# A change to a kernel

A Trainium2 kernel in Tile for eight cores. Each change is traced through the code before it is run; then its result is given, and at the end why.

## The inputs

From the reference program:

~~~python
D_MODEL = 1024
BATCH = 1
SEQ = 256
DEPTH = 2
GRID_W = 64
CTX_LEN = 256
CHUNK = 32
EPS = 1e-6
LB_FLOOR = 1e-30
MIX_WIDTH = D_MODEL
GLA_HEADS = 4
GLA_WIDTH = MIX_WIDTH // 2
GLA_DV = GLA_WIDTH // GLA_HEADS
GLA_DK = GLA_DV // 2
GLA_QK = GLA_HEADS * GLA_DK
GLA_GATE_RANK = 16
GLA_GATE_NORM = 16.0
HGRN_HEADS = 4
HGRN_WIDTH = MIX_WIDTH - GLA_WIDTH
HGRN_DV = HGRN_WIDTH // HGRN_HEADS
HGRN_DK = 128
HGRN_QK = HGRN_HEADS * HGRN_DK
IN_SPLITS = (GLA_QK, GLA_QK, GLA_WIDTH, GLA_WIDTH, GLA_GATE_RANK, GLA_GATE_RANK,
             HGRN_QK, HGRN_QK, HGRN_QK, HGRN_WIDTH, HGRN_WIDTH)
IN_WIDTH = sum(IN_SPLITS)
D_FF = 256 * math.ceil(8 * D_MODEL / 3 / 256)
N_EXPERTS = 8
TOP_K = 2
D_EXPERT = 7 * D_MODEL // 2
N_DENSE = (DEPTH + 1) // 2
N_MOE = DEPTH // 2
kernel_name = "hybrid_gla_hgrn2_moe_diffusion_block"
_drawn_inputs = setup_float32
def setup_float32(seed: int = 0) -> dict:
    key = jax.random.key(0)
    ks = jax.random.split(key, 24)
    nrm = lambda k, shape, s: jax.random.normal(k, shape, jnp.float32) * s
    D = D_MODEL
    return {
        "x": nrm(ks[0], (BATCH, SEQ, D), 1.0),
        "c": nrm(ks[1], (BATCH, D), 1.0),
        "ctx": nrm(ks[2], (BATCH, CTX_LEN, D), 1.0),
        "c_ctx": nrm(ks[3], (D,), 1.0),
        "w_mod": nrm(ks[4], (DEPTH, D, 6 * D), 0.5 * D ** -0.5),
        "b_mod": nrm(ks[5], (DEPTH, 6 * D), 0.01),
        "norm1_g": 1.0 + nrm(ks[6], (DEPTH, D), 0.05),
        "norm2_g": 1.0 + nrm(ks[7], (DEPTH, D), 0.05),
        "w_in": nrm(ks[8], (DEPTH, D, IN_WIDTH), D ** -0.5),
        "gla_gate_w2": nrm(ks[9], (DEPTH, 2, GLA_GATE_RANK, GLA_QK), GLA_GATE_RANK ** -0.5),
        "gla_gate_b": nrm(ks[10], (DEPTH, 2, GLA_QK), 0.1),
        "gla_norm_g": 1.0 + nrm(ks[11], (DEPTH, GLA_DV), 0.05),
        "hgrn_norm_g": 1.0 + nrm(ks[12], (DEPTH, HGRN_DV), 0.05),
        "hgrn_lb": 1.0 + nrm(ks[13], (DEPTH, 2, HGRN_QK), 0.1),
        "w_out": nrm(ks[14], (DEPTH, MIX_WIDTH, D), MIX_WIDTH ** -0.5),
        "ffn_w1": nrm(ks[15], (N_DENSE, D, D_FF), D ** -0.5),
        "ffn_w3": nrm(ks[16], (N_DENSE, D, D_FF), D ** -0.5),
        "ffn_w2": nrm(ks[17], (N_DENSE, D_FF, D), D_FF ** -0.5),
        "moe_router": nrm(ks[18], (N_MOE, D, N_EXPERTS), D ** -0.5),
        "moe_w1": nrm(ks[19], (N_MOE, N_EXPERTS, D, D_EXPERT), D ** -0.5),
        "moe_w3": nrm(ks[20], (N_MOE, N_EXPERTS, D, D_EXPERT), D ** -0.5),
        "moe_w2": nrm(ks[21], (N_MOE, N_EXPERTS, D_EXPERT, D), D_EXPERT ** -0.5),
        "final_norm_g": 1.0 + nrm(ks[22], (D,), 0.05),
    }
def setup_float32(seed=0):
    import zlib
    import numpy as np
    out = dict(_drawn_inputs(seed))
    spreads = {}
    factors = {'gla_gate_b': 5.952, 'gla_norm_g': 3.845, 'hgrn_norm_g': 4.35, 'hgrn_lb': 8.0}
    for name, (base, spread) in spreads.items():
        noise = np.random.default_rng([zlib.crc32(name.encode()), seed]).standard_normal(out[name].shape)
        drawn = base * np.exp(spread * noise) if base else spread * noise
        out[name] = __import__('jax').numpy.asarray(drawn.astype(out[name].dtype))
    for name, factor in factors.items():
        out[name] = (out[name] * factor).astype(out[name].dtype)
    return out
def setup_inputs():
    return {k: jnp.asarray(v).astype(jnp.bfloat16) for k, v in setup_float32(0).items()}
~~~

## The kernel

This version passes the check below. Parts that the changes do not touch are left out, as marked.

~~~python
import numpy as np
import ml_dtypes
import concourse.bass as bass
from concourse import mybir
F32 = mybir.dt.float32
BF = mybir.dt.bfloat16
I32 = mybir.dt.int32
U32 = mybir.dt.uint32
I16 = mybir.dt.int16
AF = mybir.ActivationFunctionType
OP = mybir.AluOpType
ALL8 = ("core_a", "core_b", "hbm")
# ... lines 13 to 28 left out
def _tap(nc, name, ap):
    pass
def _core_table():
    t = np.zeros((8, 128, 16), np.float32)
    for c in range(8):
# ... lines 34 to 36 left out
        if gla:
            r0 = 64 * (c % 2)
# ... lines 39 to 47 left out
def kernel(tc, ins, outs):
    nc = tc.nc
    out = outs[0]
    pid = nc.partition_id()
    V, T, GP = nc.vector, nc.tensor, nc.gpsimd
    class _Pinned:
        def __getattr__(self, name):
            f = getattr(nc.scalar, name)
            return lambda *a, **k: tc.keep_in_program_order(f(*a, **k))
    S = _Pinned()
    table = lambda name: S.preload_act_table_set(name)
    LNEXP, SIGM, SILU = "natural_log_exp_and_others", "sigmoid_and_others", "silu_and_others"
    SYNC = mybir.DependencyInfo(mybir.DependencyClass.Sync, mybir.DependencyReason.DATA)
    def dma(out, in_, after=None):
        d = nc.sync.dma_start(out, in_)
        if after is not None:
            tc.add_manual_dep(d.ins, after.ins.name, SYNC, reason="load order")
# ... lines 65 to 71 stand in the diff
    msk = np.stack([same & (i >= j), same & (i <= j)], 1).astype(np.int16)
    d_mask = nc.inline_tensor(msk, name="c_mask")
    d_iota = nc.inline_tensor(np.tile(np.arange(256, dtype=np.float32), (128, 1)), name="c_iota")
    tri = np.zeros((128, 2, 128), np.float32)
    tri[:, 0] = np.triu(np.ones((128, 128)), 1)
    tri[:, 1] = 1
    d_tri = nc.inline_tensor(tri.astype(ml_dtypes.bfloat16), name="c_tri")
    offs = {}
    gl = pid // 4
    h4 = pid % 4
# ... lines 82 to 90 left out
    es = ExitStack()
    with es:
        cst = es.enter_context(tc.sbuf_pool(name="cst", bufs=1))
        wp = es.enter_context(tc.sbuf_pool(name="wp", bufs=1))
        ap_ = es.enter_context(tc.sbuf_pool(name="act", bufs=1))
        ps = es.enter_context(tc.psum_pool(name="ps", bufs=8))
        def psum(shape, dt=F32, name="ps"):
            return ps.tile(shape, dt, name=name, tag="ps")
        def load_win(l, gates=(None,) * 6):
            w = [wp.tile([128, 3, 8, 128], BF, name="win", tag=f"win{z}") for z in range(2)]
            src = ins["w_in"][l].rearrange("(k p) c -> p k c", p=128)
# ... lines 102 to 110 left out
        def fold_gate(ws):
            w, wr, w2 = ws
            pt = psum([32, 8, 128], BF, name="pwr")
# ... lines 114 to 117 left out
            for d in range(2):
                V.tensor_scalar(w[0][:, d], w[0][:, d], mH, None, OP.mult)
                for k4 in range(2):
                    pc = psum([128, 4, 128], name="pcomp")
                    for k in range(4):
                        T.matmul(pc[:, k, :], wrt[:, 4 * k4 + k, :], w2[:, d * 128:d * 128 + 128], start=True, stop=True)
                    dst = w[0][:, d, 4 * k4:4 * k4 + 4, :]
                    V.scalar_tensor_tensor(dst, pc[:], mG, dst, OP.mult, OP.add)
            return w
        def load_mod(l, after=None):
            w = [wp.tile([128, 4, 768], BF, name="wmod", tag=f"wmod{z}") for z in range(2)]
            for z in range(2):
                dma(w[z][:], ins["w_mod"][l].rearrange("(k p) c -> p k c", p=128)[:, 4 * z:4 * z + 4, :], after)
            return w
        def load_wout(l, after):
            w = [wp.tile([128, 4, 1024], BF, name="wout", tag=f"wout{z}") for z in range(2)]
            for z in range(2):
                dma(w[z][:], ins["w_out"][l].rearrange("(k p) c -> p k c", p=128)[:, 4 * z:4 * z + 4, :], after)
            return w
        ld = nc.scalar.dma_start
        cT = cst.tile([128, 2, 8], BF, name="cT")
        ld(cT[:, 0, :], ins["c"][0].rearrange("(k p) -> p k", p=128))
        ld(cT[:, 1, :], ins["c_ctx"][:].rearrange("(k p) -> p k", p=128))
        wm0 = load_mod(0)
        vec = cst.tile([72, 128], BF, name="vec")
        ld(vec[48:60, :], ins["b_mod"][:].rearrange("l (k n) -> (l k) n", n=128))
# ... lines 144 to 155 stand in the diff
        cgp, cgn, clo, chi = (core[:, n:n + 1] for n in range(4, 8))
        ones = cst.tile([128, 128], BF, name="ones")
        GP.memset(ones[:], 1.0)
        epsT = cst.tile([128, 1], F32, name="epsT")
        V.memset(epsT[:], 1e-6)
        negC = cst.tile([128, 1], F32, name="negC")
        V.memset(negC[:], -C50)
        scb = cst.tile([128, 8, 2], BF, name="scb")
# ... lines 164 to 197 stand in the diff
            sc_v = []
            for l in range(2):
                t = cst.tile([128, 6, 2], F32, name=f"scv{l}")
                if l == 0:
                    V.memset(t[:, 0, :], P50)
                    V.memset(t[:, 1, :], 1e-30 * P50)
                    V.tensor_copy(t[:, 2, :], mH.to_broadcast([128, 2]))
                else:
                    V.tensor_scalar(t[:, 2, :], lb1[:], -1.0, 1.0, OP.mult, OP.add)
                    V.tensor_scalar(t[:, 2, :], t[:, 2, :], mH, None, OP.mult)
                    V.tensor_scalar(t[:, 0, :], t[:, 2, :], mG, P50, OP.add, OP.mult)
                    V.tensor_scalar(t[:, 1, :], lb1[:], mH, 1e-30, OP.mult, OP.max)
                    V.tensor_scalar(t[:, 1, :], t[:, 1, :], P50, None, OP.mult)
                V.tensor_scalar(t[:, 3, :], t[:, 2, :], -1.0, None, OP.mult)
                V.tensor_scalar(t[:, 4, :], vt[:, 64 + 2 * l:66 + 2 * l], mG, None, OP.mult)
                V.tensor_scalar(t[:, 5, :], t[:, 4, :], BIG, None, OP.add)
                sc_v.append(t)
            ng = cst.tile([128, 2], F32, name="ng")
            V.tensor_scalar(ng[:], vt[:, 68:70], mG, None, OP.mult)
            V.scalar_tensor_tensor(ng[:], vt[:, 70:72], mH, ng[:], OP.mult, OP.add)
            return sc_v, ng
        def collectives(pairs, shared_in=False, **kw):
            with tc.collective(replica_groups=G8, shared_outs=[o for o, _ in pairs],
                               shared_ins=[i for _, i in pairs] if shared_in else [], sems=len(pairs)) as cc:
                incs = [cc.remote_dma_broadcast_einops(o, i, remote_sem=sem, **kw) for sem, (o, i) in zip(cc.sems, pairs)]
                for sem, inc, (o, i) in zip(cc.sems, incs, pairs):
                    cc.wait_inc(sem, inc, acquire=[o], acquire_for_writing=[i] if shared_in else [])
# ... lines 225 to 230 stand in the diff
                for k in range(8):
                    T.matmul(pm[:, n, :], w[k // 4][:, k % 4, n * 128:n * 128 + 128], scb[:, k, :], start=(k == 0), stop=(k == 7))
            m = cst.tile([128, 6, 2], F32, name=f"mown{l}")
            mark["mod"] = V.tensor_tensor(m[:], pm[:], vt[:, 48 + 6 * l:54 + 6 * l].unsqueeze(2).to_broadcast([128, 6, 2]), OP.add)
            ma = cst.tile([128, 8, 12], F32, name=f"mall{l}")
            collective(ma[:], m[:].rearrange("p a b -> p (a b)"), repeat="R p f -> S p R f")
            mv = ma[:].rearrange("p r f -> p (r f)").rearrange("p (j k s) -> p j k s", j=6, k=8)
            A = []
            for q, base in ((1, 0), (4, 16)):
                a = cst.tile([128, 8, 2], F32, name=f"A{l}_{q}")
                gn = vt[:, base + 8 * l:base + 8 * l + 8].unsqueeze(2).to_broadcast([128, 8, 2])
# ... lines 242 to 290 stand in the diff
        for d in range(2):
            s = cst.tile([128, 4, 128], BF, name=f"scz{d}")
            GP.memset(s[:], 0.0)
            scz.append(s)
        Gb = []
        for d in range(2):
            g = cst.tile([128, 513], F32, name=f"Gb{d}")
            V.memset(g[:, 0:1], 0.0)
            Gb.append(g)
        def mixer(l, hA, w, after_select, between):
# ... lines 301 to 312 stand in the diff
            blocks = ("zf", "zb", "q", "g", "k")
            def project(part, bs):
                for b in bs:
                    n = blocks.index(b)
                    if last and part == 0 and b in "qg":
                        continue
                    for k in range(8):
                        T.matmul(p[b][:, 256 * part:256 * part + 256], w[n // 3][:, n % 3, k, :], hs[:, k, 256 * part:256 * part + 256],
                                 start=(k == 0), stop=(k == 7))
            def project_v(part):
                for t in range(2):
                    for k in range(8):
                        T.matmul(pv[:, 2 * part + t, :], hs[:, k, 256 * part + t * 128:256 * part + t * 128 + 128], w[1][:, 2, k, :],
# ... lines 326 to 336 left out
            qs = slice(256, 512) if last else slice(0, 512)
            table(SIGM)
            sig = []
            for d, b in enumerate(("zf", "zb")):
                s = ap_.tile([128, 512], F32, name="sig", tag=f"sig{d}")
                S.activation(s[:], p[b][:], AF.Sigmoid, bias=sv[:, 4, d:d + 1])
                sig.append(s)
            sq = ap_.tile([128, 512], F32, name="sgq", tag="sgq")
            S.activation(sq[:, qs], p["q"][:, qs], AF.Sigmoid)
            table(LNEXP)
            qh = ap_.tile([128, 512], BF, name="qh", tag="qh")
            GP.tensor_scalar(sq[:, qs], sq[:, qs], mH, qsG, OP.mult, OP.add)
            V.tensor_tensor(qh[:, qs], p["q"][:, qs], sq[:, qs], OP.mult)
            qt, kt, af, Ls, Ds, kds, qas = [], [], [], [], [], [], []
            for d, b in enumerate(("zf", "zb")):
                L = ap_.tile([128, 512], F32, name="L", tag=f"L{d}")
                S.activation(L[:], sig[d][:], AF.Ln, scale=sv[:, 0, d:d + 1], bias=sv[:, 1, d:d + 1])
                Ls.append(L)
            kc = ap_.tile([128, 512], BF, name="kc", tag="kcb")
# ... lines 356 to 363 left out
            lat = slice(32 * c0, 512)
            Es = []
            for d, b in enumerate(("zf", "zb")):
                L = Ls[d]
# ... lines 368 to 402 left out
            for d in range(2):
                Df = Ds[d][:].rearrange("p c j -> p (c j)")
                Ep = ap_.tile([128, 512], BF, name="Ep", tag=f"Ep{d}")
# ... lines 406 to 410 left out
                k_ = ap_.tile([128, 512], BF, name="kt", tag=f"kt{d}")
# ... lines 412 to 442 left out
            sg = ap_.tile([128, 512], F32, name="sgg", tag="sgg")
# ... lines 444 to 456 left out
            P = [{}, {}]
            U = [None, None]
            if last:
                pS = psum([128, 2, 128], name="pS")
                for d in range(2):
                    for t in range(2):
                        T.matmul(pS[:, d, :], ktk[d][:, t, :], vb[:, t, :], start=(t == 0), stop=(t == 1))
                    U[d] = ap_.tile([128, 128], BF, name="U", tag=f"U{d}", bufs=4)
                    V.tensor_copy(U[d][:], pS[:, d, :])
            for s in range(n_s):
                for d in range(2):
                    c = order[d][s]
                    t = c // 4
                    if t not in P[d] and s < n_s - 1:
                        pp = psum([128, 4, 128], name="P")
                        T.matmul(pp[:], ktk[d][:, t, :], vblk[:, t], start=True, stop=True)
                        P[d] = {t: pp}
                    if U[d] is not None:
                        T.matmul(oT[:, 32 * c:32 * c + 32], U[d][:], qas[d][:, c, :], start=False, stop=(s == n_s - 1 and d == 1), skip_group_check=True)
                    if s == n_s - 1:
                        continue
                    pc = P[d][t][:, c % 4, :]
                    un = ap_.tile([128, 128], BF, name="U", tag=f"U{d}", bufs=4)
                    if U[d] is None:
                        V.tensor_copy(un[:], pc)
                    else:
                        V.scalar_tensor_tensor(un[:], U[d][:], af[d][:, c:c + 1], pc, OP.mult, OP.add)
                    U[d] = un
            between()
# ... lines 486 to 494 stand in the diff
            V.tensor_tensor(uH[:], oT[:, 256:512], ggH[:], OP.mult)
            if not last:
                uc = ap_.tile([128, 256], BF, name="uc", tag="uc")
                V.tensor_tensor(uc[:], oT[:, 0:256], gg[:, 0:256], OP.mult)
            S.activation(rs[:, qs], pss[:, qs], AF.Ln, scale=1.0 / 128, bias=epsT[:])
            S.activation(rb[:, qs], rs[:, qs], AF.Exp, scale=-0.5)
            n = 32 if last else 64
# ... lines 502 to 537 stand in the diff
            win = fold_gate(win0)
            sc_v, ng = head_vectors()
        W = {}
        def stream0():
            after = mark["hs"]
            late_constants(after)
            W["wo"] = load_wout(0, after)
            W["f13"] = []
            for n in ("1", "3"):
                f = wp.tile([128, 8, 352], BF, name="f" + n, tag="f" + n)
                dma(f[:], ins["ffn_w" + n][0].rearrange("(k p) c -> p k c", p=128), after)
                W["f13"].append(f)
            f2 = wp.tile([128, 3, 1024], BF, name="f2", tag="f2")
            dma(f2[:, 0:2, :], ins["ffn_w2"][0, 0:256, :].rearrange("(m p) c -> p m c", p=128), after)
            dma(f2[0:96, 2, :], ins["ffn_w2"][0, 256:352, :], after)
            W["f2"] = f2
# ... lines 554 to 572 stand in the diff
                if n % 3 == 2:
# ... lines 574 to 581 stand in the diff
        hid = ap_.tile([128, 3, 512], BF, name="hid", tag="hh")
        for m, (m0, mk) in enumerate(((0, 128), (128, 128), (256, 96))):
            pr = []
            for wi in range(2):
# ... lines 586 to 592 stand in the diff
            if m == 0:
# ... lines 594 to 645 stand in the diff
        lg = ap_.tile([32, 8], F32, name="lg")
        V.tensor_copy(lg[:], pl[:])
        mx8 = ap_.tile([32, 8], F32, name="mx8")
        ix8 = ap_.tile([32, 8], U32, name="ix8")
        V.max_with_indices(mx8[:], ix8[:], lg[:])
# ... lines 651 to 654 left out
        S.activation(tw[:, 1:2], tw[:, 0:1], AF.Exp)
        V.tensor_scalar(tw[:, 2:3], tw[:, 1:2], 1.0, None, OP.add)
        V.reciprocal(tw[:, 2:3], tw[:, 2:3])
        V.tensor_tensor(tw[:, 3:4], tw[:, 1:2], tw[:, 2:3], OP.mult)
        gt = ap_.tile([32, 8], F32, name="gt")
# ... lines 660 to 666 stand in the diff
        ge = ap_.tile([32, 8], F32, name="ge")
        gsel = ap_.tile([32, 8, 8], F32, name="gsel")
# ... lines 669 to 675 stand in the diff
        psl = psum([32, 9], name="psl")
        T.matmul(psl[:, 0:8], tri[0:32, 0, 0:32], mem[:], start=True, stop=False)
        T.matmul(psl[:, 0:8], tri[0:32, 1, 0:32], mcs[:, 0:8], start=False, stop=True)
        T.matmul(psl[:, 8:9], tri[0:32, 1, 0:32], mcs[:, 8:9], start=True, stop=True)
        slot = ap_.tile([32, 8], F32, name="slot")
        V.tensor_scalar(slot[:], mem[:], -1000.0, 1000.0, OP.mult, OP.add)
# ... lines 682 to 697 stand in the diff
                    T.matmul(pgs[k // 4][:, k % 4, :], hx[k // 4][:, a, (k % 4) * 128:(k % 4) * 128 + 128], oh[:, a, :],
                             start=(a == 0 and k % 4 == 0), stop=(a == 7 and k % 4 == 3), skip_group_check=True)
            for k in range(8):
                if k % 2:
# ... lines 702 to 710 stand in the diff
                    for m in range(4):
# ... lines 712 to 726 stand in the diff
                            V.tensor_scalar(ohg[:, a, :], io, slot[:, a:a + 1], ge[:, a:a + 1], OP.is_equal, OP.mult)
                    for a in range(8):
                        T.transpose(pS[:, a * 32:a * 32 + 32], ohg[:, a, :], ident[0:32, 0:32])
                    V.tensor_copy(Sg[:], pS[:])
# ... lines 731 to 765 stand in the diff
~~~

## The check

Each version is built for the chip and then run in the instruction-level simulator with its race detector on. The run must end, and the outputs must be finite and agree with the reference within bounds. A version can fail by a data race, a semaphore race, a deadlock, NaN or inf, wrong values, a read of memory that it has not written, or a refusal by the build. The simulator fills memory that was never written with NaN and refuses most reads of bytes that still belong to an earlier tile. Tile gives a tile its slot at its first write; tiles of one tag take their slots in the order in which the code first writes them, while other ready work may be reordered; a deadlock over slots is found when the kernel is built.

## Change 1, to the kernel above

~~~diff
--- before.py
+++ after.py
@@ -65,7 +65,6 @@
         return d
     ident_np = np.eye(128, dtype=np.float32)
     d_ident = nc.inline_tensor(ident_np.astype(ml_dtypes.bfloat16), name="c_ident")
-    d_ident32 = nc.inline_tensor(ident_np, name="c_ident32")
     d_core = nc.inline_tensor(_core_table(), name="c_core")
     j, i = np.meshgrid(np.arange(128), np.arange(128), indexing="ij")
     same = (i // 32) == (j // 32)
@@ -144,12 +143,11 @@
         ld(vec[0:16, :], ins["norm1_g"][:].rearrange("l (k n) -> (l k) n", n=128))
         ident = cst.tile([128, 128], BF, name="ident")
         ld(ident[:], d_ident[:, :])
-        xin = ap_.tile([64, 1024], BF, name="xin")
+        xin = ap_.tile([64, 1024], BF, name="xin", tag="hh")
+        nc.sync.dma_start(xin[0:32, :], ins["x"][0, bass.ds(pid * 32, 32), :])
         ld(xin[32:64, :], ins["ctx"][0])
-        for r in range(4):
-            nc.sync.dma_start(xin[8 * r:8 * r + 8, :], ins["x"][0, bass.ds(pid * 8 + 64 * r, 8), :])
         ld(vec[16:32, :], ins["norm2_g"][:].rearrange("l (k n) -> (l k) n", n=128))
-        vec2 = cst.tile([12, 128], BF, name="vec2")
+        vec2 = cst.tile([20, 128], BF, name="vec2")
         core = cst.tile([128, 16], F32, name="core")
         nc.sync.dma_start(core[:], d_core[bass.ds(pid, 1), :, :].rearrange("o p f -> (o p) f"))
         mG, mH, qsG, BIG = (core[:, n:n + 1] for n in range(4))
@@ -164,34 +162,34 @@
         table(SILU)
         S.activation(scb[:].rearrange("p k s -> p s k"), cT[:], AF.Silu)
         V.memset(vec[32:48, :], 0.0)
-        x = cst.tile([64, 1024], F32, name="x")
-        GP.tensor_copy(x[:], xin[:])
+        x = cst.tile([128, 8, 64], F32, name="x")
+        pxT = psum([128, 8, 64], BF, name="pxT")
+        for k in range(8):
+            T.transpose(pxT[:, k, :], xin[:, k * 128:k * 128 + 128], ident[0:64, 0:64])
+        V.tensor_copy(x[:], pxT[:])
         pv_ = psum([128, 60], BF, name="pvec")
         T.transpose(pv_[:], vec[0:60, :], ident[0:60, 0:60])
-        vt = cst.tile([128, 72], F32, name="vt")
+        vt = cst.tile([128, 80], F32, name="vt")
         V.tensor_copy(vt[:, 0:60], pv_[:])
         mask = cst.tile([128, 2, 128], I16, name="mask")
         iota = cst.tile([128, 256], F32, name="iota")
         tri = cst.tile([32, 2, 32], BF, name="tri")
-        ident32 = cst.tile([32, 32], F32, name="ident32")
-        fgB = cst.tile([32, 1024], BF, name="fgB")
         rtb = cst.tile([128, 8, 8], BF, name="rtb")
         def late_constants(after):
             dma(mask[:], d_mask[:, :, :], after)
             dma(iota[:], d_iota[:, :], after)
             dma(tri[:], d_tri[0:32, :, 0:32], after)
-            dma(ident32[:], d_ident32[0:32, 0:32], after)
-            dma(fgB[:], ins["final_norm_g"][:].unsqueeze(0).to_broadcast([32, 1024]), after)
             dma(rtb[:], ins["moe_router"][0].rearrange("(k p) e -> p k e", p=128), after)
         def load_head_vectors(after):
             dma(vec2[0:4, :], ins["hgrn_lb"][:].rearrange("l d n -> (l d) n")[:, bass.ds(h4 * 128, 128)], after)
             dma(vec2[4:8, :], ins["gla_gate_b"][:].rearrange("l d n -> (l d) n")[:, bass.ds(b2 * 128, 128)], after)
             dma(vec2[8:10, :], ins["gla_norm_g"][:, :], after)
             dma(vec2[10:12, :], ins["hgrn_norm_g"][:, :], after)
+            dma(vec2[12:20, :], ins["final_norm_g"][:].rearrange("(k n) -> k n", n=128), after)
         def head_vectors():
-            pv2 = psum([128, 12], BF, name="pvec2")
-            T.transpose(pv2[:], vec2[:], ident[0:12, 0:12])
-            V.tensor_copy(vt[:, 60:72], pv2[:])
+            pv2 = psum([128, 20], BF, name="pvec2")
+            T.transpose(pv2[:], vec2[:], ident[0:20, 0:20])
+            V.tensor_copy(vt[:, 60:80], pv2[:])
             lb1 = cst.tile([128, 2], F32, name="lb1")
             V.tensor_tensor(lb1[:], vt[:, 62:64], vt[:, 60:62], OP.subtract)
             S.activation(lb1[:], lb1[:], AF.Sigmoid)
@@ -225,6 +223,12 @@
         def collective(o, i, **kw):
             collectives([(o, i)], **kw)
         mark = {}
+        def warm(n, after):
+            pw = psum([128, 512], name="pw")
+            for _ in range(n):
+                w_ = T.matmul(pw[:], ones[:], scz[0][:].rearrange("p a b -> p (a b)"), start=True, stop=True)
+                tc.add_manual_dep(w_.ins, after.ins.name, SYNC, reason="clock")
+                tc.keep_in_program_order(w_)
         def modulation(l, w):
             pm = psum([128, 6, 2], name="pm")
             for n in range(6):
@@ -242,49 +246,45 @@
                 V.scalar_tensor_tensor(a[:], mv[:, q], 1.0, gn, OP.add, OP.mult)
                 A.append((a, mv[:, q - 1]))
             return A, mv
-        def gate_rows(l, mv):
-            gates = []
-            for q in (2, 5):
-                gb = ap_.tile([128, 8, 64], BF, name="gb", tag="gb", bufs=2)
-                GP.tensor_copy(gb[:].rearrange("p k (s n) -> p k s n", s=2), mv[:, q].unsqueeze(3).to_broadcast([128, 8, 2, 32]))
-                g = cst.tile([64, 1024], BF, name=f"gate{q}", tag=f"gate{q}")
-                for hh in range(2):
-                    pg = psum([64, 512], name="pgate")
-                    for k in range(4):
-                        T.matmul(pg[:, k * 128:k * 128 + 128], gb[:, hh * 4 + k, :], ident[:], start=True, stop=True)
-                    S.copy(g[:, hh * 512:hh * 512 + 512], pg[:])
-                gates.append(g)
-            return gates
-        def squares(n, src, hh, ss):
-            sq = ap_.tile([64, 512], BF, name="sq", tag="sq", bufs=2)
-            S.activation(sq[:n], src[:n, hh * 512:hh * 512 + 512], AF.Square, accum_out=ss[:n, hh:hh + 1])
-        def rstd_of(n, ss):
-            r = ap_.tile([64, 1], F32, name="rstd", tag="rstd", bufs=2)
-            V.tensor_tensor(r[:n], ss[:n, 0:1], ss[:n, 1:2], OP.add)
-            S.activation(r[:n], r[:n], AF.Ln, scale=1.0 / 1024, bias=epsT[:n])
-            S.activation(r[:n], r[:n], AF.Exp, scale=-0.5)
+        def squares(n, z, pss):
+            sq = ap_.tile([128, 4, 64], BF, name="sq", tag="sq", bufs=2)
+            S.activation(sq[:, :, 0:n], x[:, 4 * z:4 * z + 4, 0:n], AF.Square)
+            for k in range(4):
+                T.matmul(pss[:, 0:n], ones[:], sq[:, k, 0:n], start=(z == 0 and k == 0), stop=(z == 1 and k == 3))
+            return sq
+        def rstd_of(p_, n, pss):
+            r = ap_.tile([128, 64], F32, name="rstd", tag="rstd", bufs=2)
+            S.activation(r[:p_, :n], pss[:p_, :n], AF.Ln, scale=1.0 / 1024, bias=epsT[:p_])
+            S.activation(r[:p_, :n], r[:p_, :n], AF.Exp, scale=-0.5)
             return r
-        def sums():
-            return ap_.tile([64, 2], F32, name="ss", tag="ss", bufs=2)
-        def norm_gather(A, n, ss, src=None):
-            Am, B = A
-            src = x if src is None else src
-            ss = rstd_of(n, ss)
-            xh = ap_.tile([64, 1024], BF, name="xh", tag="xh")
-            V.tensor_scalar(xh[:n], src[:n], ss[:n], None, OP.mult)
-            pt = psum([128, 8, n], BF, name="pxt")
-            for k in range(8):
-                T.transpose(pt[:, k, :], xh[:n, k * 128:k * 128 + 128], ident[0:n, 0:n])
-            tmp = ap_.tile([128, 8, n], F32, name="htmp", tag="sgq")
+        def over(a, n):
             s_ = n // 32
-            v = lambda t: t[:].rearrange("p k (s n) -> p k s n", s=s_)
-            bc = lambda a: a[:, :, 0:s_].unsqueeze(3).to_broadcast([128, 8, s_, 32])
-            V.tensor_tensor(v(tmp), v(pt), bc(Am), OP.mult)
-            hT = ap_.tile([128, 8, n], BF, name="hT", tag="hT")
-            mark["hT"] = V.tensor_tensor(v(hT), v(tmp), bc(B), OP.add)
-            hA = ap_.tile([128, 8, 8, n], BF, name="hA", tag="hA")
-            collective(hA[:].rearrange("p r k n -> p r (k n)"), hT[:].rearrange("p k n -> p (k n)"), repeat="R p f -> S p R f")
+            return a[:, :, 0:s_].unsqueeze(3).to_broadcast([128, a.shape[1], s_, 32])
+        def streams(t):
+            return t.rearrange("p k (s n) -> p k s n", n=32)
+        def gather_h(parts):
+            hA = [ap_.tile([128, 8, 4, 64], BF, name="hA", tag=f"hA{z}") for z in range(2)]
+            collectives([(hA[z][:].rearrange("p r k n -> p r (k n)"), h[:].rearrange("p k n -> p (k n)"))
+                         for z, h in enumerate(parts)], repeat="R p f -> S p R f")
             return hA
+        def norm_gather(AB, pss):
+            A, B = AB
+            xa = ap_.tile([128, 8, 64], BF, name="xa", tag="xa")
+            parts = []
+            for z in range(2):
+                sl = slice(4 * z, 4 * z + 4)
+                V.tensor_tensor(streams(xa[:, sl]), streams(x[:, sl]), over(A[:, sl], 64), OP.mult)
+            r = ap_.tile([128, 64], BF, name="rb16", tag="rb16")
+            r32 = ap_.tile([128, 64], F32, name="r32", tag="r32")
+            S.activation(r32[:], pss[:, 0:64], AF.Ln, scale=1.0 / 1024, bias=epsT[:])
+            S.activation(r[:], r32[:], AF.Exp, scale=-0.5)
+            for z in range(2):
+                sl = slice(4 * z, 4 * z + 4)
+                V.tensor_tensor(xa[:, sl], xa[:, sl], r[:].unsqueeze(1).to_broadcast([128, 4, 64]), OP.mult)
+                h = ap_.tile([128, 4, 64], BF, name="hT", tag=f"hT{z}")
+                mark["hT"] = V.tensor_tensor(streams(h[:]), streams(xa[:, sl]), over(B[:, sl], 64), OP.add)
+                parts.append(h)
+            return gather_h(parts)
         vblk = cst.tile([128, 4, 4, 128], BF, name="vblk")
         GP.memset(vblk[:], 0.0)
         scz = []
@@ -301,12 +301,14 @@
             last = l == 1
             sv = sc_v[l]
             hs = ap_.tile([128, 8, 512], BF, name="hs", tag="hs")
-            mark["hs"] = V.tensor_copy(hs[:, :, 0:256].rearrange("p k (R n) -> p k R n", n=32), hA[:, :, :, 32:64].rearrange("p R k n -> p k R n"))
+            for z in range(2):
+                mark["hs"] = V.tensor_copy(hs[:, 4 * z:4 * z + 4, 0:256].rearrange("p k (R n) -> p k R n", n=32),
+                                           hA[z][:, :, :, 32:64].rearrange("p R k n -> p k R n"))
             hh = ap_.tile([128, 8, 256], BF, name="hh", tag="hh")
             for k in range(8):
-                lat = hA[:, :, k, 0:32].rearrange("p R (r i) -> p R r i", r=4)
-                S.activation(hs[:, k, 256:512].rearrange("p (r R i) -> p r R i", r=4, R=8), lat.rearrange("p R r i -> p r R i"), AF.Copy, scale=mG)
-                V.tensor_scalar(hh[:, k, :].rearrange("p (R i r) -> p R i r", R=8, i=8), lat.rearrange("p R r i -> p R i r"), mH, None, OP.mult)
+                lat = hA[k // 4][:, :, k % 4, 0:32]
+                S.activation(hs[:, k, 256:512].rearrange("p (R n) -> p R n", R=8), lat, AF.Copy, scale=mG)
+                V.tensor_scalar(hh[:, k, :].rearrange("p (h c r) -> p r h c", h=2, r=4), lat.rearrange("p (r h) c -> p r h c", r=4), mH, None, OP.mult)
                 V.tensor_tensor(hs[:, k, 256:512], hs[:, k, 256:512], hh[:, k, :], OP.add)
             p = {b: psum([128, 512], name="p" + b) for b in ("zf", "zb", "q", "g", "k")}
             pv = psum([128, 4, 128], name="pv")
@@ -486,9 +488,10 @@
             sq2 = ap_.tile([128, 512], BF, name="sq2", tag="gg")
             S.activation(sq2[:, qs], oT[:, qs], AF.Square)
             pss = psum([128, 512], name="pss")
-            T.matmul(pss[:, qs], ones[:], sq2[:, qs], start=True, stop=True)
+            mark["pss"] = T.matmul(pss[:, qs], ones[:], sq2[:, qs], start=True, stop=True)
+            warm(11, mark["pss"])
             rs = ap_.tile([128, 512], F32, name="rs", tag="rs")
-            rb = ap_.tile([128, 512], BF, name="rb", tag="rb")
+            rb = ap_.tile([128, 512], BF, name="rb", tag="qh")
             uG = ap_.tile([128, 256], BF, name="uG", tag="uG")
             uH = ap_.tile([128, 256], BF, name="uH", tag="uH")
             V.tensor_tensor(uG[:], oT[:, 256:512], ggG[:], OP.mult)
@@ -502,36 +505,74 @@
             mx = ap_.tile([128, 8, n], BF, name="mx", tag=f"mx{n}")
             V.tensor_tensor(uG[:], uG[:], rb[:, 256:512], OP.mult)
             V.tensor_tensor(uH[:], uH[:], rb[:, 256:512], OP.mult)
-            V.tensor_tensor(mx[:, :, 0:32].rearrange("p s (r i) -> p s r i", r=4),
-                            uG[:].rearrange("p (r s i) -> p s r i", r=4, s=8),
-                            uH[:].rearrange("p (s i r) -> p s r i", s=8, i=8), OP.add)
+            V.tensor_tensor(mx[:, :, 0:32].rearrange("p (r h) c -> p r h c", r=4),
+                            uG[:].rearrange("p (r h c) -> p r h c", r=4, h=2),
+                            uH[:].rearrange("p (h c r) -> p r h c", h=2, r=4), OP.add)
             if not last:
                 V.tensor_tensor(mx[:, :, 32:64], uc[:].rearrange("p (s i) -> p s i", s=8),
                                 rb[:, 0:256].rearrange("p (s i) -> p s i", s=8), OP.mult)
             mr = ap_.tile([128, 8, n], BF, name="mr", tag=f"mr{n}")
             collective(mr[:], mx[:], rearrange="R p S f -> S p R f")
             return mr
-        def add_gated(y, g, n, hh, ss):
-            sl = slice(hh * 512, hh * 512 + 512)
-            t = ap_.tile([64, 512], F32, name="gy", tag="sgq" if hh == 0 else "sgg")
-            V.tensor_tensor(t[:n], y, g[:n, sl], OP.mult)
-            V.tensor_tensor(x[:n, sl], x[:n, sl], t[:n], OP.add)
-            squares(n, x, hh, ss)
-        def out_proj(mr, w, g, n):
-            ss = sums()
-            for hh in range(2):
-                py = psum([64, 512], name="py")
-                for k in range(8):
-                    mark["py"] = T.matmul(py[:n], mr[:, k, :], w[k // 4][:, k % 4, hh * 512:hh * 512 + 512], start=(k == 0), stop=(k == 7))
-                add_gated(py[:n], g, n, hh, ss)
-            return ss
+        def add_gated(py, gate, n, z, pss):
+            sl = slice(4 * z, 4 * z + 4)
+            t = ap_.tile([128, 4, 64], F32, name="gy", tag=f"gy{z}")
+            V.tensor_tensor(streams(t[:, :, 0:n]), streams(py), over(gate[:, sl], n), OP.mult)
+            V.tensor_tensor(x[:, sl, 0:n], x[:, sl, 0:n], t[:, :, 0:n], OP.add)
+            return squares(n, z, pss)
+        def exchange_sum(yps, n, gate):
+            yrs = [ap_.tile([128, 8, 4 * n], BF, name="yr", tag=f"hA{z}") for z in range(2)]
+            collectives([(yr[:], yp) for yr, yp in zip(yrs, yps)], rearrange="R p S f -> S p R f")
+            pss = psum([128, 64], name="pss")
+            for z in range(2):
+                py = psum([128, 4, n], name="pys")
+                for r in range(8):
+                    T.matmul(py[:], ident[:], yrs[z][:, r, :], start=(r == 0), stop=(r == 7))
+                sq = add_gated(py[:], gate, n, z, pss)
+                sqs[z] = sq
+            return pss
+        sqs = [None, None]
+        def out_proj(mr, w, gate, n):
+            pss = psum([128, 64], name="pss")
+            for z in range(2):
+                py = psum([128, 4, n], name="py")
+                for m in range(4):
+                    for k in range(8):
+                        T.matmul(py[:, m, :], w[k // 4][:, k % 4, (4 * z + m) * 128:(4 * z + m) * 128 + 128], mr[:, k, :],
+                                 start=(k == 0), stop=(k == 7))
+                sqs[z] = add_gated(py[:], gate, n, z, pss)
+            return pss
+        def pss_rows():
+            pr = psum([32, 1], name="prow")
+            for z in range(2):
+                for k in range(4):
+                    T.matmul(pr[:], sqs[z][:, k, 0:32], ones[:, 0:1], start=(z == 0 and k == 0), stop=(z == 1 and k == 3))
+            return rstd_of(32, 1, pr)
+        def token_rows(src, rr):
+            pt = psum([32, 1024], BF, name="prt")
+            for k in range(8):
+                T.transpose(pt[:, k * 128:k * 128 + 128], src[:, k, :], ident[:])
+            o = [ap_.tile([32, 512], BF, name="rows", tag=f"Ep{z}") for z in range(2)]
+            V.tensor_scalar(o[0][:], pt[:, 0:512], rr[0:32, 0:1], None, OP.mult)
+            S.activation(o[1][:], pt[:, 512:1024], AF.Copy, scale=rr[0:32, 0:1])
+            return o
         table(LNEXP)
+        xn = ap_.tile([128, 8, 64], F32, name="xn", tag="kc")
+        pss = psum([128, 64], name="pss")
+        for z in range(2):
+            squares(64, z, pss)
+        r0 = rstd_of(128, 64, pss)
+        V.tensor_tensor(xn[:], x[:], r0[:].unsqueeze(1).to_broadcast([128, 8, 64]), OP.mult)
         A, mv = modulation(0, wm0)
         m_mod = mark["mod"]
-        ss = sums()
-        for hh in range(2):
-            squares(64, xin, hh, ss)
-        hA = norm_gather(A[0], 64, ss, xin)
+        parts = []
+        for z in range(2):
+            sl = slice(4 * z, 4 * z + 4)
+            V.tensor_tensor(streams(xn[:, sl]), streams(xn[:, sl]), over(A[0][0][:, sl], 64), OP.mult)
+            h = ap_.tile([128, 4, 64], BF, name="hT", tag=f"hT{z}")
+            mark["hT"] = V.tensor_tensor(streams(h[:]), streams(xn[:, sl]), over(A[0][1][:, sl], 64), OP.add)
+            parts.append(h)
+        hA = gather_h(parts)
         load_head_vectors(None)
         win0 = load_win(0, (None, m_mod, m_mod, mark["hT"], mark["hT"], mark["hT"]))
         with tc.issue_after(mark["hT"].ins):
@@ -554,19 +595,17 @@
             W["wm"] = load_mod(1, after)
         def between0():
             W["mod1"] = modulation(1, W["wm"])
-            W["gates"] = gate_rows(0, mv)
         mr = mixer(0, hA, win, stream0, between0)
         f13, f2 = W["f13"], W["f2"]
-        gates = W["gates"]
-        ss = out_proj(mr, W["wo"], gates[0], 64)
-        hA = norm_gather(A[1], 64, ss)
+        pss = out_proj(mr, W["wo"], mv[:, 2], 64)
+        hA = norm_gather(A[1], pss)
+        warm(7, mark["hT"])
         table(SILU)
-        m_ffn = None
         mw1 = ins["moe_w1"][0, 0].rearrange("(k p) c -> p k c", p=128)
         mw3 = ins["moe_w3"][0, 0].rearrange("(k p) c -> p k c", p=128)
         mw2 = ins["moe_w2"][0, 0].rearrange("(m p) c -> p m c", p=128)
         tags = ["E0", "E1", "E2", "E3", "f1", "f3", "f2", "wmod0", "wmod1", "win0", "win1", "wout0", "wout1"]
-        def moe_pieces(a, b, after=None):
+        def moe_pieces(a, b, after=None, room=None):
             ps_ = []
             for n in range(a, b):
                 g = n // 3
@@ -574,8 +613,11 @@
                     src, shape = mw2[:, 4 * g:4 * g + 4, :], [128, 4, 1024]
                 else:
                     src, shape = (mw1, mw3)[n % 3][:, :, g * 512:g * 512 + 512], [128, 8, 512]
-                w = wp.tile(shape, BF, name="mw", tag=tags[n % len(tags)])
-                dma(w[:], src, after)
+                if room:
+                    w = room[n % 2][:].rearrange("p a b -> p (a b)").rearrange("p (a b) -> p a b", a=shape[1])
+                else:
+                    w = wp.tile(shape, BF, name="mw", tag=tags[n % len(tags)])[:]
+                dma(w, src, after)
                 ps_.append(w)
             return ps_
         pieces = []
@@ -586,7 +628,7 @@
                 pp = psum([128, 512], name="pf")
                 for k in range(8):
                     T.matmul(pp[:mk], f13[wi][:, k, m0:m0 + mk],
-                             hA[:, :, k, :].rearrange("p s (j t) -> p t s j", t=4), start=(k == 0), stop=(k == 7))
+                             hA[k // 4][:, :, k % 4, :], start=(k == 0), stop=(k == 7))
                 pr.append(pp)
             sl_ = ap_.tile([128, 512], F32, name="fsl", tag=f"sig{m % 2}")
             m_ffn = S.activation(sl_[:mk], pr[0][:mk], AF.Silu)
@@ -594,52 +636,43 @@
                 win1 = load_win(1, (m_ffn,) * 6)
                 pieces.extend(moe_pieces(0, 2, m_ffn))
             V.tensor_tensor(hid[:mk, m, :], sl_[:mk], pr[1][:mk], OP.mult)
-        ypt = ap_.tile([128, 2, 4, 512], BF, name="yp", tag="hs")
-        yps = []
-        for hh in range(2):
-            yp = ypt[:, hh]
-            for t in range(4):
+        ypt = ap_.tile([128, 2, 8, 4, 64], BF, name="yp", tag="hs")
+        yps = [ypt[:, z] for z in range(2)]
+        for z in range(2):
+            for n in range(4):
+                c = (4 * z + n) * 128
                 pp = psum([128, 512], name="pf2")
                 for m, mk in enumerate((128, 128, 96)):
-                    T.matmul(pp[:], hid[:mk, m, t * 128:t * 128 + 128], f2[:mk, m, hh * 512:hh * 512 + 512], start=(m == 0), stop=(m == 2))
-                (V.tensor_copy if t % 2 == 0 else S.copy)(yp[:, t, :], pp[:])
-            yps.append(yp)
+                    T.matmul(pp[:], f2[:mk, m, c:c + 128], hid[:mk, m, :], start=(m == 0), stop=(m == 2))
+                (V.tensor_copy if n % 2 == 0 else S.copy)(yps[z][:, :, n, :], pp[:].rearrange("p (s j) -> p s j", s=8))
         A1, mv1 = W["mod1"]
         win = fold_gate(win1)
         table(LNEXP)
-        yrs = [ap_.tile([64, 512], BF, name="yr", tag=f"kt{hh}") for hh in range(2)]
-        collectives([(yr[:], yp) for yr, yp in zip(yrs, yps)], shared_in=True, reduce="R (S p) t n -> S (p t) n", op=OP.add)
-        ss = sums()
-        for hh in range(2):
-            add_gated(yrs[hh][:], gates[1], 64, hh, ss)
-        _tap(nc, "x2", x[:])
+        pss = exchange_sum([y.rearrange("p s k j -> p s (k j)") for y in yps], 64, mv[:, 5])
         A = A1
-        hA = norm_gather(A[0], 64, ss)
+        hA = norm_gather(A[0], pss)
+        warm(7, mark["hT"])
         def stream1():
             W["wo"] = load_wout(1, mark["hs"])
             pieces.extend(moe_pieces(2, 8, mark["hs"]))
-        def between1():
-            W["gates"] = gate_rows(1, mv1)
-        mr = mixer(1, hA, win, stream1, between1)
-        gates, wo1 = W["gates"], W["wo"]
-        ss = out_proj(mr, wo1, gates[0], 32)
+        mr = mixer(1, hA, win, stream1, lambda: None)
+        wo1 = W["wo"]
+        pieces.extend(moe_pieces(8, 10, mark["pss"]))
+        pss = out_proj(mr, wo1, mv1[:, 2], 32)
         rt32 = cst.tile([128, 8, 8], F32, name="rt32")
         V.tensor_copy(rt32[:], rtb[:])
         Am, Bm = A[1]
-        ss = rstd_of(32, ss)
-        xh = ap_.tile([32, 1024], F32, name="xh32", tag="hh")
-        V.tensor_scalar(xh[:], x[0:32], ss[0:32], None, OP.mult)
-        xhb = ap_.tile([32, 1024], BF, name="xhb", tag="xh")
-        S.copy(xhb[:], xh[:])
-        hx = [ap_.tile([32, 8, 512], BF, name="hx", tag=tag) for tag in ("hA", "hs")]
-        collectives([(hx[z][:], xhb[:, 512 * z:512 * z + 512]) for z in range(2)], repeat="R p f -> S p R f")
-        pt = psum([128, 8, 32], F32, name="pxt")
-        for k in range(8):
-            T.transpose(pt[:, k, :], xh[:, k * 128:k * 128 + 128], ident32[:])
+        r = rstd_of(128, 32, pss)
+        xb = ap_.tile([128, 8, 32], BF, name="xb", tag="xa")
+        V.tensor_copy(xb[:], x[:, :, 0:32])
+        rows = token_rows(xb, pss_rows())
         h32 = ap_.tile([128, 8, 32], F32, name="h32", tag="sgq")
-        bc = lambda a: a[:, :, 0:1].to_broadcast([128, 8, 32])
-        V.tensor_tensor(h32[:], pt[:], bc(Am), OP.mult)
-        V.tensor_tensor(h32[:], h32[:], bc(Bm), OP.add)
+        V.tensor_tensor(h32[:], x[:, :, 0:32], Am[:, :, 0:1].to_broadcast([128, 8, 32]), OP.mult)
+        V.tensor_tensor(h32[:], h32[:], r[:, 0:32].unsqueeze(1).to_broadcast([128, 8, 32]), OP.mult)
+        V.tensor_tensor(h32[:], h32[:], Bm[:, :, 0:1].to_broadcast([128, 8, 32]), OP.add)
+        hxt = [ap_.tile([128, 8, 512], BF, name="hx", tag=("hs", "hx1")[z]) for z in range(2)]
+        hx = [t[0:32] for t in hxt]
+        collectives([(hx[z], rows[z][:]) for z in range(2)], repeat="R p f -> S p R f")
         pl = psum([32, 8], name="pl")
         for k in range(8):
             T.matmul(pl[:], h32[:, k, :], rt32[:, k, :], start=(k == 0), stop=(k == 7))
@@ -660,7 +693,7 @@
         gt2 = ap_.tile([32, 8], F32, name="gt2")
         V.tensor_scalar(gt[:], iota[0:32, 0:8], ixf[:, 0:1], tw[:, 2:3], OP.is_equal, OP.mult)
         V.tensor_scalar(gt2[:], iota[0:32, 0:8], ixf[:, 1:2], tw[:, 3:4], OP.is_equal, OP.mult)
-        V.tensor_tensor(gt[:], gt[:], gt2[:], OP.add)
+        m_gt = V.tensor_tensor(gt[:], gt[:], gt2[:], OP.add)
         gA = ap_.tile([32, 8, 8], F32, name="gA")
         collective(gA[:], gt[:], repeat="R p f -> S p R f")
         _tap(nc, "gA", gA[:])
@@ -669,7 +702,8 @@
         V.tensor_tensor(gsel[:], gA[:], core[0:32, 8:16].unsqueeze(1).to_broadcast([32, 8, 8]), OP.mult)
         V.tensor_reduce(ge[:], gsel[:], mybir.AxisListType.X, OP.add)
         mem = ap_.tile([32, 8], BF, name="mem")
-        V.tensor_scalar(mem[:], ge[:], 0.0, None, OP.is_gt)
+        m_mem = V.tensor_scalar(mem[:], ge[:], 0.0, None, OP.is_gt)
+        pieces.extend(moe_pieces(10, 13, m_mem))
         mcs = ap_.tile([32, 9], BF, name="mcs")
         V.memset(mcs[:, 0:1], 0.0)
         V.tensor_tensor_scan(mcs[:, 1:9], ones[0:32, 0:8], mem[:], 0.0, OP.mult, OP.add)
@@ -682,16 +716,19 @@
         V.tensor_tensor(slot[:], slot[:], psl[:, 0:8], OP.add)
         cnt = ap_.tile([32, 1], I32, name="cnt")
         V.tensor_copy(cnt[:], psl[:, 8:9])
-        yps = [ap_.tile([128, 2, 512], BF, name="yp2", tag=f"L{hh}")[:] for hh in range(2)]
+        yps = [ap_.tile([128, 8, 4, 32], BF, name="yp2", tag=f"L{z}") for z in range(2)]
+        yf = [ap_.tile([128, 4, 256], BF, name="yf", tag=f"sig{z}") for z in range(2)]
+        for z in range(2):
+            GP.memset(yf[z][:], 0.0)
         def moe_pass(base):
             io = iota[0:32, base:base + 128]
             oh = ap_.tile([32, 8, 128], BF, name="oh", tag="kc")
-            ohg = ap_.tile([32, 8, 128], BF, name="ohg", tag="xin")
+            ohg = ap_.tile([32, 8, 128], BF, name="ohg", tag="xin" if base == 0 else "kc")
             for a in range(8):
                 m_oh = V.tensor_scalar(oh[:, a, :], io, slot[:, a:a + 1], None, OP.is_equal)
             if base == 0:
-                pieces.extend(moe_pieces(8, 21, m_oh))
-            xT = ap_.tile([128, 8, 128], BF, name="xT", tag="rs")
+                warm(4, m_mem)
+            xT = ap_.tile([128, 8, 128], BF, name="xT", tag="rs" if base == 0 else "xin")
             pgs = [psum([128, 4, 128], name="pg") for _ in range(2)]
             for a in range(8):
                 for k in range(8):
@@ -702,9 +739,16 @@
                     S.activation(xT[:, k, :], pgs[k // 4][:, k % 4, :], AF.Identity, scale=Am[:, k, 0:1], bias=Bm[:, k, 0:1])
                 else:
                     m_xT = V.tensor_scalar(xT[:, k, :], pgs[k // 4][:, k % 4, :], Am[:, k, 0:1], Bm[:, k, 0:1], OP.mult, OP.add)
+            if base == 0:
+                with tc.If(n_e > 128):
+                    moe_pass(128)
+                pieces.extend(moe_pieces(13, 21))
             acc = [psum([128, 512], name="acc") for _ in range(2)]
             for g in range(7):
-                pc = pieces[3 * g:3 * g + 3] if base == 0 else moe_pieces(3 * g, 3 * g + 3)
+                if base == 0:
+                    pc = pieces[3 * g:3 * g + 3]
+                else:
+                    pc = moe_pieces(3 * g, 3 * g + 2, room=hxt)
                 pr = []
                 for wi in range(2):
                     pp = psum([128, 4, 128], name="pe")
@@ -712,15 +756,17 @@
                         for k in range(8):
                             T.matmul(pp[:, m, :], pc[wi][:, k, m * 128:m * 128 + 128], xT[:, k, :], start=(k == 0), stop=(k == 7))
                     pr.append(pp)
-                s1 = ap_.tile([128, 512], F32, name="es", tag=f"sig{g % 2}")
+                s1 = ap_.tile([128, 512], F32, name="es", tag=("sgq", "sgg")[g % 2])
                 S.activation(s1[:], pr[0][:].rearrange("p m n -> p (m n)"), AF.Silu)
-                he = ap_.tile([128, 4, 128], BF, name="he", tag="he", bufs=2)
+                he = ap_.tile([128, 4, 128], BF, name="he", tag="he" if base == 0 else "kt0", bufs=2 if base == 0 else 1)
                 V.tensor_tensor(he[:].rearrange("p m n -> p (m n)"), s1[:], pr[1][:].rearrange("p m n -> p (m n)"), OP.mult)
+                if base:
+                    pc.extend(moe_pieces(3 * g + 2, 3 * g + 3, room=hxt))
                 for m, hh in [(m, hh) for m in range(4) for hh in range(2)] if g < 6 else [(m, hh) for hh in range(2) for m in range(4)]:
                     T.matmul(acc[hh][:], he[:, m, :], pc[2][:, m, hh * 512:hh * 512 + 512],
                              start=(g == 0 and m == 0), stop=(g == 6 and m == 3))
                 if g == 0:
-                    Sg = ap_.tile([128, 256], BF, name="Sg", tag="Sg")
+                    Sg = ap_.tile([128, 256], BF, name="Sg", tag="Sg" if base == 0 else "kt1")
                     pS = psum([128, 256], BF, name="pS")
                     with tc.issue_after(m_xT.ins):
                         for a in range(8):
@@ -731,35 +777,26 @@
             for hh in range(2):
                 ys = ap_.tile([128, 512], BF, name="ys", tag=("sgq", "sgg")[hh])
                 S.copy(ys[:], acc[hh][:])
-                for t in range(2):
-                    pp = psum([128, 512], name="pyo")
-                    T.matmul(pp[:], Sg[:].rearrange("p (s t) -> p t s", t=2)[:, t, :], ys[:], start=True, stop=True)
-                    o = yps[hh][:, t, :]
+                for m in range(2):
+                    pp = psum([128, 2, 256], name="pyo")
+                    for i in range(2):
+                        T.matmul(pp[:, i, :], ys[:, (2 * m + i) * 128:(2 * m + i) * 128 + 128], Sg[:], start=(i == 0), stop=bool(base) and i == 1, skip_group_check=True)
+                    yk = yf[hh][:, 2 * m:2 * m + 2, :]
                     if base:
-                        V.tensor_tensor(o, o, pp[:], OP.add)
-                    elif t == 0:
-                        V.tensor_copy(o, pp[:])
-                    else:
-                        S.copy(o, pp[:])
+                        V.tensor_copy(yk, pp[:])
+                        continue
+                    T.matmul(pp[:], ident[:], yk, start=False, stop=True, skip_group_check=True)
+                    (V.tensor_copy if m == 0 else S.copy)(yps[hh][:, :, 2 * m:2 * m + 2, :], pp[:].rearrange("p k (s n) -> p s k n", s=8))
         table(SILU)
+        n_e = nc.values_load(cnt[0:1, 0:1], min_val=0, max_val=256)
         moe_pass(0)
-        n_e = nc.values_load(cnt[0:1, 0:1], min_val=0, max_val=256)
-        with tc.If(n_e > 128):
-            moe_pass(128)
-        yrs = [ap_.tile([32, 512], BF, name="yr2", tag=f"kt{hh}") for hh in range(2)]
-        collectives([(yr[:], yp) for yr, yp in zip(yrs, yps)], shared_in=True, reduce="R (S p) t n -> S (p t) n", op=OP.add)
-        ss = sums()
         table(LNEXP)
-        for hh in range(2):
-            add_gated(yrs[hh][:], gates[1], 32, hh, ss)
-        ss = rstd_of(32, ss)
-        fa = []
+        pss = exchange_sum([y[:].rearrange("p s k n -> p s (k n)") for y in yps], 32, mv1[:, 5])
+        xb = ap_.tile([128, 8, 32], BF, name="xb", tag="xa")
+        V.tensor_tensor(xb[:], x[:, :, 0:32], vt[:, 72:80].unsqueeze(2).to_broadcast([128, 8, 32]), OP.mult)
+        fo = token_rows(xb, pss_rows())
+        fa = [wp.tile([32, 8, 512], BF, name="fa", tag=f"wout{z}") for z in range(2)]
+        collectives([(a[:], o[:]) for a, o in zip(fa, fo)], repeat="R p f -> S p R f")
+        dst = out[0].rearrange("(s p) d -> p s d", s=8)
         for z in range(2):
-            fo = ap_.tile([32, 512], BF, name="fo", tag=f"Ep{z}")
-            V.scalar_tensor_tensor(fo[:], x[0:32, 512 * z:512 * z + 512], ss[0:32], fgB[:, 512 * z:512 * z + 512], OP.mult, OP.mult)
-            fa.append((wp.tile([32, 8, 512], BF, name="fa", tag=f"wout{z}"), fo))
-        collectives([(a[:], o[:]) for a, o in fa], repeat="R p f -> S p R f")
-        dst = out[0].rearrange("(r s i) d -> r i s d", r=4, s=8)
-        for z in range(2):
-            for r in range(4):
-                (nc.sync if r % 2 else nc.scalar).dma_start(dst[r, :, :, 512 * z:512 * z + 512], fa[z][0][8 * r:8 * r + 8, :, :])
+            (nc.scalar, nc.sync)[z].dma_start(dst[:, :, 512 * z:512 * z + 512], fa[z][:])
~~~

### Trace

1. Hunks in order.
 - Constants: `c_ident32`, `ident32` and `fgB` go. `xin` moves to tag `hh` and takes tokens `pid*32..+31`. `vec2` grows to 20 rows and `vt` to 80 columns.
 - `x` becomes `[128, 8, 64]` F32, filled by transposes through `pxT`.
 - New `warm`. `gate_rows` and `sums` go. `squares`, `rstd_of` and `norm_gather` are rewritten feature-major. `hA` splits into `hA0`/`hA1`.
 - Mixer: new token order, `rb` on tag `qh`, and `warm(11, ...)`.
 - `exchange_sum`, `pss_rows` and `token_rows` are new; `out_proj` swaps its operands.
 - FFN output is feature-major, and the reducing collective becomes an exchange plus matmuls.
 - MoE: `hxt` on `hs`/`hx1`; the overflow pass nests in pass 0 with `room=hxt`; `yf` carries its result; pieces load in new groups.
 - Output: one DMA per half.

2. Input. `xin[0:32]` and `xin[32:64]` are both DMA-filled, so all 64 rows are written. For each k, `pxT[:, k, :]` is the transpose of `[64,128]`, and the bf16 tile takes 1024 bytes of one bank. Column n<32 of `x` is a latent token and n≥32 a context token, which matches the two `s` values of `mv`.

3. Token order. Core R holds tokens 32R..32R+31, so R = 2r+h with grid column 32h+c.
 - The GLA side writes `(R n)`, which is natural order.
 - The HGRN side writes `hh` as `(h c r)`, index 4·(32h+c)+r. For R=3, c=5: r=1, h=1, index 149; the grid column is 37 and 4·37+1=149.
 - On the way back, `mx` reads `uG` as `(r h c)` and `uH` as `(h c r)`, both into slot `(r h)`=R.
 - The final store uses `(s p)`, token 32s+p. The permutation is consistent throughout.

4. Norm. `squares` sums over partitions with `ones` as stationary, eight matmuls in one group: start at z=0,k=0 and stop at z=1,k=3. `pss` has its own bank, so `py` starts cannot clear its bits. `over(A[:, sl], 64)` is `[128,4,2,32]`, matching `streams`. With n=32, s_=1 and the shape is `[128,4,1,32]`. `r` and `xa` are bf16 on this path, a small rounding. The router path keeps `r` and `h32` in F32, so top-2 selection does not take that rounding.

5. Are four column groups in one `py` bank legal? In `out_proj`, m=0 finishes all 8 k before m=1 starts. A start clears bits, not data, as the Trainium skill's page on PSUM states, so finished groups keep their sums.

6. FFN exchange. `f2[:mk, m, c:c+128]` against `hid` gives `[128 features, 512 tokens (s j)]`, copied to `yps[z][:, :, n, :]`, `[128,8,64]`. The exchange has the shape form of `mr`: `[128,8,256]` to `[128,8,256]`. Eight identity matmuls over r sum the shards in F32. `yr` is 4096 bytes in `hA{z}`, the same as `hA`. The removed `shared_in=True` took its `acquire_for_writing` away. Could `ypt` (tag `hs`) be overwritten while it is sent? The next `hs` is written in mixer 1, after the sum and gather; the passing `mx` and `hT` sends use the same no-`shared_in` call, and `hT` is rewritten later. The call's body is not printed, so this stays a small residual doubt.

7. `pss_rows` reads `sqs[z][:, k, 0:32]`. Both `sq` tiles live in a two-slot tag and are written for columns 0:n with n=32 by `out_proj` or `exchange_sum`, so nothing unwritten is read. `rstd` has two slots for `r` and `rr`. `token_rows` has VectorE and ScalarE read halves of the same bank; Tile orders same-bank accesses of two engines within a tensor. Dtype, shape and ident sizes fit, at 2048 bytes.

8. Final gain. `vec2[12:20]` is loaded by `load_head_vectors`, transposed with `ident[0:20, 0:20]` into `vt[:, 60:80]`, and read as `vt[:, 72:80]`, feature 128k+p. It is written before it is read.

9. `warm`. `scz` is bound before the first call, and `ones` and `scz` hold finite data. `pw` takes a fresh bank that nobody reads. Its manual deps point backward: `mark["pss"]`, `mark["hT"]`, `m_mem`. No cycle arises.

10. Nested pass, slots.
 - Outer `oh` (`kc`) is read only by the gather, before the `If`. Nested `oh` then `ohg` share `kc`; `ohg` is written at g=0, after the nested gather.
 - Nested `xT` takes `xin`; outer `ohg` first writes `xin` after the `If`. Outer `xT` stays in `rs`.
 - Nested `he` and `Sg` use `kt0`/`kt1`, free by then. `es` and `ys` use `sgq`/`sgg`; `yf` now owns `sig0`/`sig1`.
 - Outer `acc`, `Sg` and `he` are created after the `If`, so no outer PSUM tile except released ones crosses it.

11. Nested weights. Room index is n%2. g=0: n=0 in room 0, n=1 in room 1, then n=2 in room 0 after the `pe` matmuls, since it is emitted after `he`. g=1: n=3 in room 1, n=4 in room 0 after `acc` reads n=2, n=5 in room 1. g=6: 18 in 0, 19 in 1, 20 in 0. The nested gather reads `hx` before the first of these DMAs in code; the outer gather is earlier still. Tile tracks these as write-after-read.

12. Pieces over 13 tags. Pieces 8 and 9 take `wmod1` and `win0` after mixer 1; 10 to 12 take `win1`, `wout0`, `wout1` after `out_proj`. None needs a release beyond the `If`. Pieces 13 to 20 need pieces 0 to 7 released, whose readers come after the `If`; their DMAs also stand after it. Issuing them ahead of the g loop is how the old 8..20 group stood, and releases follow readers. A cycle across the `If` would need 13 placed before it, which is not so.

13. Combine. `pp[:, 0]` starts and `pp[:, 1]` does not: its bits were just cleared, so it overwrites. The identity matmul then adds `yk` over 512 columns. Without overflow `yf` is zero from its memset; with it, nested copies fill all of m=0,1 for both hh. Sg column a·32+i gives `(s n)`. `n_e` is loaded before `moe_pass(0)`.

14. Space. Added: `hx1` 8 KiB, `gy` 2, `xa` 1, under 1 KiB of small tiles. Gone: gates 4, `fgB` 2, `x` 2, `gb` 2, `xh` 2, `sq` 1, `rb` 1, plus `ident32`. The balance falls.

15. Forecast: no fault was followed to a failure. The riskiest new access is the reuse of `hxt` for weights inside the `If`; the nested gather preceding `moe_pieces(3 * g, 3 * g + 2, room=hxt)` closes it. What doubt remains lies in the partial-tile collective output `t[0:32]` and the builder's handling of the nested `If`. A pass is expected.

Verdict before the run: it passes the check (chance of passing: 77 in 100).

### Result

The version passed the check.

## Why change 1 passed

A near version deadlocked:

~~~text
concourse.bass_interp.DeadlockException: Deadlock detected!
Tile mw_1960 (needed by I-1961, InstDMACopy from kernel.py::62) is waiting for a slot of tag 'hs' of pool 'act' (bufs=1); all of that tag's slots are held by hx_1696.
Tile mw_1962 (needed by I-1963, InstDMACopy from kernel.py::62) is waiting for a slot of tag 'hx1' of pool 'act' (bufs=1); all of that tag's slots are held by hx_1697.
If the tiles on a line above must be live at the same time, raise bufs= for their tag or give some of them another tag.
Core 0, ins I-1965, InstDMACopy from kernel.py::62 deadlocked waiting for instruction I-1961, InstDMACopy from kernel.py::62 to start in instruction I-1965
[cut]
~~~

From that version to this one:

~~~diff
--- before.py
+++ after.py
@@ -606,5 +606,5 @@
         mw2 = ins["moe_w2"][0, 0].rearrange("(m p) c -> p m c", p=128)
         tags = ["E0", "E1", "E2", "E3", "f1", "f3", "f2", "wmod0", "wmod1", "win0", "win1", "wout0", "wout1"]
-        def moe_pieces(a, b, after=None, tags_=None):
+        def moe_pieces(a, b, after=None, room=None):
             ps_ = []
             for n in range(a, b):
@@ -614,6 +614,9 @@
                 else:
                     src, shape = (mw1, mw3)[n % 3][:, :, g * 512:g * 512 + 512], [128, 8, 512]
-                w = ap_.tile(shape, BF, name="mw", tag=tags_[n % 3]) if tags_ else wp.tile(shape, BF, name="mw", tag=tags[n % len(tags)])
-                dma(w[:], src, after)
+                if room:
+                    w = room[n % 2][:].rearrange("p a b -> p (a b)").rearrange("p (a b) -> p a b", a=shape[1])
+                else:
+                    w = wp.tile(shape, BF, name="mw", tag=tags[n % len(tags)])[:]
+                dma(w, src, after)
                 ps_.append(w)
             return ps_
@@ -668,6 +671,7 @@
         V.tensor_tensor(h32[:], h32[:], r[:, 0:32].unsqueeze(1).to_broadcast([128, 8, 32]), OP.mult)
         V.tensor_tensor(h32[:], h32[:], Bm[:, :, 0:1].to_broadcast([128, 8, 32]), OP.add)
-        hx = [ap_.tile([32, 8, 512], BF, name="hx", tag=("hs", "hx1")[z]) for z in range(2)]
-        collectives([(hx[z][:], rows[z][:]) for z in range(2)], repeat="R p f -> S p R f")
+        hxt = [ap_.tile([128, 8, 512], BF, name="hx", tag=("hs", "hx1")[z]) for z in range(2)]
+        hx = [t[0:32] for t in hxt]
+        collectives([(hx[z], rows[z][:]) for z in range(2)], repeat="R p f -> S p R f")
         pl = psum([32, 8], name="pl")
         for k in range(8):
@@ -742,5 +746,8 @@
             acc = [psum([128, 512], name="acc") for _ in range(2)]
             for g in range(7):
-                pc = pieces[3 * g:3 * g + 3] if base == 0 else moe_pieces(3 * g, 3 * g + 3, tags_=("hs", "hx1", "hs"))
+                if base == 0:
+                    pc = pieces[3 * g:3 * g + 3]
+                else:
+                    pc = moe_pieces(3 * g, 3 * g + 2, room=hxt)
                 pr = []
                 for wi in range(2):
@@ -754,4 +761,6 @@
                 he = ap_.tile([128, 4, 128], BF, name="he", tag="he" if base == 0 else "kt0", bufs=2 if base == 0 else 1)
                 V.tensor_tensor(he[:].rearrange("p m n -> p (m n)"), s1[:], pr[1][:].rearrange("p m n -> p (m n)"), OP.mult)
+                if base:
+                    pc.extend(moe_pieces(3 * g + 2, 3 * g + 3, room=hxt))
                 for m, hh in [(m, hh) for m in range(4) for hh in range(2)] if g < 6 else [(m, hh) for hh in range(2) for m in range(4)]:
                     T.matmul(acc[hh][:], he[:, m, :], pc[2][:, m, hh * 512:hh * 512 + 512],
~~~

The weak place is weight streaming inside `with tc.If(n_e > 128):`, in memory that held `hx`. The nested gather, also inside the `If`, still reads `hx`.

The near version asked for new `mw` tiles on tags `hs` and `hx1`. The message names `mw_1960` waiting for `hs`, held by `hx_1696`, and `mw_1962` waiting for `hx1`, held by `hx_1697`. The tiles were created before the `If` and last read inside it, so their release likely comes only after that unit. The message does not print the release. That a new tile waits while every slot of its tag is held comes from the message.

The passing version requests no slot there: `w = room[n % 2][:]` writes views of `hxt`, itself already allocated as `[128, 8, 512]`. The view `p (a b) -> p a b` with `a=4` covers the same 4096 elements. Overwriting becomes an ordinary dependency: each DMA waits for the tracked earlier readers, first the nested gather.

With two rooms for three pieces, `moe_pieces(3 * g + 2, 3 * g + 3, room=hxt)` stands after the `pe` matmuls. Written earlier, it would replace `pc[0]` before its readers in code order; that version was not run.

On a chip. No chip run of this version is shown, and a pass in the simulator leaves that open.

The trace in hindsight. The forecast was right. Steps 10 to 12 decided it: room 0 and room 1 rotation, later pieces after the `If`, and nested tags free by then. Step 15 named `hxt` reuse as the riskiest access, but closed it only by read order. It did not notice that views need no slot release, which is what the near version lacked. One statement in step 6 is false: it says that the call's body is not printed, but `collectives` stands in full in the kernel, down to its `cc.wait_inc` line. Its doubt about `ypt` was also needless, because `rearrange=` is a push and mixer 1 writes `hs` only after a gather from all eight cores, each of which has by then summed this core's shard. Step 10's `kt0`/`kt1` rested on left-out mixer lines. The check settles both doubts of step 15, the `t[0:32]` output and the builder's handling of the nested `If`; whether any core took that arm in the run is not printed.

To carry over. When a conditional block reuses memory of a tile created outside and still read inside it, check whether the code asks for a new tile on that tag or writes a view of the live tile. For views, check that every overwrite stands after the last read of the old contents.
